# A change to a kernel

A Trainium2 kernel in raw Bass. Each change is traced through the code before it is run; then its result is given, and at the end why.

## The inputs

From the reference program:

~~~python
D_MODEL = 1024
BATCH = 1
SEQ = 512
DEPTH = 2
GRID_W = 64
CTX_LEN = 256
N_EVEN = (DEPTH + 1) // 2
N_ODD = DEPTH // 2
NORM_EPS = 1e-6
N_MOD = 6
SSD_WIDTH = D_MODEL
SSD_HEAD_DIM = 64
SSD_HEADS = SSD_WIDTH // SSD_HEAD_DIM
SSD_STATE = 128
SSD_GROUPS = 2
SSD_CONV = 3
SSD_CHUNK = 128
SSD_XBC = SSD_WIDTH + 2 * SSD_GROUPS * SSD_STATE
DT_PROJ_SCALE = 0.1
HY_WIDTH = D_MODEL
HY_SHORT = 3
HY_BANDS = 16
HY_EMB = 1 + 2 * HY_BANDS
HY_FFN = 64
HY_FAST_DECAY = 0.3
HY_SLOW_DECAY = 1.5
HY_DECAY_TARGET = 1e-2
COL_XBC = SSD_WIDTH
COL_DT = COL_XBC + SSD_XBC
COL_HY = COL_DT + 2 * SSD_HEADS
IN_COLS = COL_HY + 3 * HY_WIDTH
MIX_WIDTH = SSD_WIDTH + HY_WIDTH
ATTN_HEAD_DIM = 64
ATTN_Q_HEADS = 16
ATTN_KV_HEADS = 4
ATTN_GROUP = ATTN_Q_HEADS // ATTN_KV_HEADS
ATTN_Q_WIDTH = ATTN_Q_HEADS * ATTN_HEAD_DIM
ATTN_KV_WIDTH = ATTN_KV_HEADS * ATTN_HEAD_DIM
QKV_COLS = ATTN_Q_WIDTH + 2 * ATTN_KV_WIDTH
ATTN_SCALE = ATTN_HEAD_DIM ** -0.5
WINDOW = 128
ATTN_BLOCK = 128
~~~

The reference program's inputs, by name, type and shape:

~~~text
x: float32 [1, 512, 1024]
c: float32 [1, 1024]
ctx: float32 [1, 256, 1024]
c_ctx: float32 [1024]
ada_w: float32 [2, 1024, 6144]
ada_b: float32 [2, 6144]
norm1_g: float32 [2, 1024]
norm2_g: float32 [2, 1024]
hy_in_w: float32 [1, 1024, 5664]
ssd_conv_w: float32 [1, 3, 1536]
ssd_conv_b: float32 [1, 1536]
ssd_dt_bias: float32 [1, 2, 16]
ssd_a_log: float32 [1, 2, 16]
ssd_d: float32 [1, 16]
ssd_norm_g: float32 [1, 1024]
hy_conv_w: float32 [1, 3, 3072]
hy_conv_b: float32 [1, 3072]
hy_w1: float32 [1, 33, 64]
hy_b1: float32 [1, 64]
hy_w2: float32 [1, 64, 64]
hy_b2: float32 [1, 64]
hy_w3: float32 [1, 64, 64]
hy_b3: float32 [1, 64]
hy_w4: float32 [1, 64, 2048]
hy_freq: float32 [1, 3, 64]
hy_bias: float32 [1, 1024]
hy_out_w: float32 [1, 2048, 1024]
attn_qkv_w: float32 [1, 1024, 1536]
attn_sinks: float32 [1, 16]
attn_out_w: float32 [1, 1024, 1024]
ffn_w_in: float32 [2, 1024, 5632]
ffn_w_out: float32 [2, 2816, 1024]
final_g: float32 [1024]
~~~

## The kernel

This version passes the check below. Parts that the changes do not touch are left out, as marked.

~~~python
import concourse.bass as bass
import numpy as np
from concourse import mybir
from contextlib import ExitStack
D = 1024
LAT, CTX = 512, 256
TOK = LAT + CTX
P = 128
KT = D // P
HEADS, HD, GROUPS, STATE = 16, 64, 2, 128
XBC_BLKS = (D + 2 * GROUPS * STATE) // P
HY_FFN, HY_BANDS = 64, 16
# ... lines 13 to 22 left out
FAR = 1.0e30
# ... lines 24 to 37 left out
IDENT, ONES, KGTJ, KLTJ, LE, GE, ROT = range(7)
# ... lines 39 to 62 left out
def plan():
    used, turn, out, last = [0, 0, 1], 0, [], None
    for kind, layer, _ in JOBS:
        n = job_blocks(kind)
        if n == 1 and kind != last:
# ... lines 68 to 75 left out
        last = kind
# ... lines 77 to 87 left out
def along(values, i):
    if isinstance(i, int):
# ... lines 90 to 93 left out
class Count:
# ... lines 95 to 104 left out
    def enter(self, i, per):
        self.i, self.per, self.base = i, per, self.n
        if not isinstance(i, int):
# ... lines 108 to 112 left out
def build_kernel(nc, A, out):
# ... lines 114 to 119 left out
    with ctx:
# ... lines 121 to 126 left out
        X = Xt[:, :].rearrange("p (k t) -> p k t", k=KT)
        hn_at = -(-nc.sbuf_base // 32) * 32
        HNt = sb("normed", [P, KT * TOK])
        w_at = -(-nc.sbuf_base // 32) * 32
        W = sb("weights", [P, SLOTS, JT, P])
        C = sb("consts", [P, 7, P])
        V = sb("vectors", [P, VEC_W])
        MOD = sb("mods", [P, 2, 48, 2])
        ROOTS = sb("filter_roots", [P, 32])
        MARK = sb("mark", [P, 2])
        GA = sb("gains", [P, 4, KT, 2])
        Tt = sb("temps", [P, 4 * TOK])
        r_at = -(-nc.sbuf_base // 32) * 32
        R = sb("phase", [P, 29184])
        wd_at = -(-nc.sbuf_base // 32) * 32
        WD = sb("w_dt", [P, KT, 32])
        spu_at = -(-nc.sbuf_base // 32) * 32
        SPU = sb("softplus_tmp", [P, 2, 192])
        def part(name, base, at, *dims):
            return nc.alloc_sbuf_tensor_at(name, [P, *dims], f32r, offset=base + 4 * at)
        WH = part("weights_hi", r_at, 26112, 2, HALF, P)
        WL = part("weights_lo", w_at, 0, SLOTS, JT, P)
        WDH, WDL = part("w_dt_hi", spu_at, 0, KT, 32), part("w_dt_lo", wd_at, 0, KT, 32)
        HNH0 = part("normed_first_hi", x_at, 0, KT, TOK)
        YGH = part("mixed_hi", r_at, 0, 2, KT, TOK)
        YGL = [part("ssd_lo", r_at, 18432, KT, TOK), part("hyena_lo", r_at, 12288, KT, TOK)]
        HNH = part("normed_hi", r_at, 16896, KT, TOK)
        HNL = part("normed_lo", hn_at, 0, KT, TOK)
        HIDH = part("hidden_hi", r_at, 0, FH, TOK)
# ... lines 156 to 162 stand in the diff
        HN = HNt[:, :].rearrange("p (k t) -> p k t", k=KT)
        T = Tt[:, :].rearrange("p (k t) -> p k t", k=4)
        def region(at, *dims):
            n = 1
            for d in dims:
                n *= d
            names = "abcd"[:len(dims)]
            ap = R[:, at:at + n]
            if len(dims) == 1:
                return ap
            return ap.rearrange(f"p ({' '.join(names)}) -> p {' '.join(names)}",
                                **{names[i]: dims[i] for i in range(1, len(dims))})
        def inside(base, at, *dims):
            n = 1
            for d in dims:
                n *= d
            names = "abcd"[:len(dims)]
            ap = base[:, at:at + n]
            if len(dims) == 1:
                return ap
            return ap.rearrange(f"p ({' '.join(names)}) -> p {' '.join(names)}",
                                **{names[i]: dims[i] for i in range(1, len(dims))})
        KS = region(0, 2, 6, D)
        UT = region(12288, 2, 6, 4, P)
        G = region(12288, KT, TOK)
        C4 = region(18432, 2, 1280)
        C3 = region(12288, 2, 1280)
        N4 = region(20992, 4, 512)
        US = [[region(23040, 512)] + [region(24064 + 512 * m, 512) for m in range(3)],
# ... lines 192 to 229 left out
        CBM = inside(HNt, 5632, 2, 2, P)
# ... lines 231 to 238 left out
        PS = ctx.enter_context(nc.psum_tensor("psum", [P, 8, 512], f32))
# ... lines 240 to 249 left out
        def dvec(name, base, i, step=1):
            at = i * step + (_cols[name] + base)
            return V[:, bass.ds(at, 1)] if not isinstance(at, int) else V[:, at:at + 1]
# ... lines 253 to 272 left out
        (fb_ready, mlp_mm, mlp_arg, mlp_red, mlp_sin,
# ... lines 274 to 277 left out
         rows_at, rows_split, nac_ready, s_seg, s_exp, s_mc, s_y, s_cb, s_cbm, s_e, s_eexp, s_z, s_ze, s_zadd,
# ... lines 279 to 283 left out
        def at_row(ap, k):
            return ap[:, bass.ds(k, 1), :].rearrange("p a b -> p (a b)")
# ... lines 286 to 341 left out
            def run(first, end, old):
                full = (end - first) // SLOTS
                def turn(i):
                    for r in range(SLOTS):
                        load([first + n * SLOTS + r for n in range(full)], i, old)
                loops(sp, full, turn)
                for g in range(first + full * SLOTS, end):
                    load([g], 0, old)
# ... lines 350 to 362 left out
        def _(pe):
            mm = pe.matmul
# ... lines 365 to 374 left out
            def tiles(gs, acc, b, n, rhs, segs, first, last, by_tile=None):
                s = gs[0] % SLOTS
                for k in range(n):
                    if by_tile:
                        by_tile[0](k)
                    st, en = first and k == 0, last and k == n - 1
                    high, low = rhs(k)
                    for lo, hi in segs:
                        mm(acc[:, lo:hi], WH[:, b, k, :], high[:, lo:hi], start=st, stop=False)
                        mm(acc[:, lo:hi], WL[:, s, HALF * b + k, :], high[:, lo:hi], start=False, stop=False)
                    if by_tile:
                        by_tile[1](k)
                    for lo, hi in segs:
                        ins = mm(acc[:, lo:hi], WH[:, b, k, :], low[:, lo:hi], start=False, stop=en)
# ... lines 389 to 403 left out
            def ada(gs, i):
                for part in range(2):
                    jobs = [g + part for g in gs]
                    s = jobs[0] % SLOTS
                    for b in range(2):
                        half_ready(jobs, i, b)
                        if part == b == 0 and not (len(gs) == 1 and PAIR[gs[0]] == 0):
                            pe.wait_ge(row_copied, along([PAIR[g] for g in gs], i))
                        for k in range(2):
                            rows = slice(64 * b + 32 * k, 64 * b + 32 * k + 32)
                            ins = mm(PS[rows, 6, :], CS[:, 4 * part + 2 * b + k, :],
                                     W[:, s, 8 * b + 4 * k:8 * b + 4 * k + 4, :].rearrange("p a c -> p (a c)"),
                                     start=part == 0, stop=part == 1)
                        ins.then_inc(blocks_done, 1)
            def flips(gs, i):
# ... lines 419 to 422 left out
                for q in range(4):
                    col = along([4 * JOBS[g][2] + 2 * q + 96 * JOBS[g][1] for g in gs], i)
                    dst = PS[:, 7, bass.ds(col, 2)] if not isinstance(col, int) else PS[:, 7, col:col + 2]
                    ins = mm(dst, row[:, q * P:q * P + P], vec("sel", 0, 2), start=True, stop=True)
# ... lines 427 to 430 left out
            def norm_sums(segs=SEGS):
                for k in range(KT):
                    pe.wait_ge(sq_ready, k + 1)
                    for a, b in segs:
                        ins = mm(NP[:, a:b], C[:, ONES, :], T[:, k % 2, a:b], start=k == 0, stop=k == KT - 1)
                    ins.then_inc(sq_mm, 1)
            def norm_sum(n, segs=SEGS):
                tiles = segs[-1][1] // P
                pe.wait_ge(sums_ready, n + 1)
                for t in range(tiles):
                    ins = mm(NS[:, 2 * t:2 * t + 2], T[:, 3, t * P:t * P + P], C[:, ONES, 0:2],
# ... lines 442 to 444 left out
                for t in range(tiles):
                    ins = mm(NP[:, t * P:t * P + P], RS[1][:, 2 * t:2 * t + 1].broadcast_to([P, P]),
                             C[:, IDENT, :], start=True, stop=True)
# ... lines 448 to 459 left out
            for layer in range(3):
                if layer:
                    pe.wait_ge(mlp_sin, layer)
                for a, b in SEGS:
                    if layer == 0:
                        ins = mm(PSF[0:64, a:b], W1S[0:HY_EMB, :], ZT[0:HY_EMB, a:b], start=True, stop=True)
                    else:
                        ins = mm(PSF[0:64, a:b], WS[0:64, layer - 1, :], HF[0:64, layer - 1, a:b],
# ... lines 468 to 472 left out
            for c in range(2):
                for t in range(6):
# ... lines 475 to 479 left out
                    for j in range(2):
                        ins = mm(PS[:, 2 * (n % 2) + j, :], HF[0:64, 2, t * P:t * P + P],
# ... lines 482 to 485 left out
                def filter_roots():
# ... lines 487 to 490 left out
                    for q in range(8):
                        ins = mm(PS[:, 4, 2 * q:2 * q + 2], SSA[:, q // 4, P * (q % 4):P * (q % 4) + P],
                                 C[:, ONES, 0:2], start=True, stop=True)
                    ins.then_inc(kg_ssq, 1)
                    pe.wait_ge(kg_root, c + 1)
                    for q in range(8):
                        ins = mm(PSF[0:1, 2048 + P * q:2048 + P * q + P], KR[:, 2 * q:2 * q + 1], C[:, IDENT, :],
# ... lines 498 to 501 left out
                for m in range(6):
# ... lines 503 to 510 left out
                    for odd in range(2):
                        ts = (2 * odd, 2 * odd + 1) if f < 2 else (4 + odd,)
                        for t in ts:
                            o = (t * 256 + f * P) if f < 2 else (1024 + (t - 4) * P)
                            ins = mm(PS[:, 2 * (n % 2) + odd, :], C3[:, j, o:o + P], SD[:, j, t, :],
# ... lines 516 to 524 left out
            def transposes_u(i, first=False):
# ... lines 526 to 532 left out
                for t in range(6):
                    tile = lat[:, t // 2, P * (t % 2):P * (t % 2) + P] if t < 4 else ctx_[:, t - 4, :]
                    ins = pe.transpose(TP[:, t * P:t * P + P], tile, C[:, IDENT, :])
                ins.then_inc(tp_mm, 1)
            def spectrum(c, f, j, bank):
                for odd in range(2):
                    ts = (2 * odd, 2 * odd + 1) if f < 2 else (4 + odd,)
                    for t in ts:
                        o = (t * 256 + f * P) if f < 2 else (1024 + (t - 4) * P)
                        ins = mm(PS[:, bank + odd, :], C4[:, j, o:o + P],
# ... lines 543 to 572 left out
            def inverse(j):
# ... lines 574 to 581 left out
                for lat in (True, False):
                    n = 256 if lat else P
                    for odd in range(2):
                        at = (0 if lat else LAT) + odd * n
                        fs = (0, 1) if lat else (4,)
                        for f in fs:
                            o = (f * 512 if lat else 1024) + odd * n
                            up = f + 2 if lat else 5
                            mm(TP[:, at:at + n], KS[:, odd, f, rows], C4[:, 0, o:o + n], start=f == fs[0], stop=False)
                            ins = mm(TP[:, at:at + n], KS[:, odd, up, rows], C4[:, 1, o:o + n], start=False,
# ... lines 592 to 618 left out
            for k in range(KT):
                for w, moved in ((WDH, HNH0), (WDL, HNH0), (WDH, HNL)):
                    for a, b in SEGS:
                        ins = mm(TP[0:32, a:b], w[:, k, :], moved[:, k, a:b],
# ... lines 623 to 625 left out
            for t in range(6):
                ins = mm(PS[:, 4, 32 * t:32 * t + 32], T[0:32, 0, t * P:t * P + P], C[0:32, IDENT, 0:32],
                         start=True, stop=True)
            ins.then_inc(dt_tok, 1)
            def transposes_x(blk):
# ... lines 631 to 635 left out
                for t in range(6):
                    ins = pe.transpose(TP[:, t * P:t * P + P], XBC[:, blk, t * P:t * P + P], C[:, IDENT, :])
                ins.then_inc(xt_mm, 1)
            for n in range(6):
                two_blocks([AT["xbc"] + n], 0, hn, between=(lambda: flips([AT["xbc"] - 2], 0)) if n == 0 else
                           None if n == 5 else (lambda: transposes_x(2 * n - 2)))
                if n == 5:
                    pe.wait_ge(nac_ready, 1)
                    pe.wait_ge(mods_b, 1)
                    for t in range(6):
                        for q in range(2):
                            ins = mm(NP[32 * q:32 * q + 32, t * P:t * P + P], NAC[:, 32 * t:32 * t + 32], C[:, IDENT, :],
# ... lines 648 to 650 left out
                if n:
                    transposes_x(2 * n - 1)
                if n == 2:
                    pe.wait_ge(dt_a, 1)
                    for d in range(2):
                        mm(PS[:, 6, 192 * 0 + 96 * d:96 * d + 96].rearrange("p (t h) -> p t h", t=6),
                           C[:, KGTJ if d == 0 else KLTJ, :], DTA[:, :, 16 * d:16 * d + 16], start=True, stop=True)
                    mm(PS[:, 6, 192:384], C[:, ONES, :], DTS[:, 192:384], start=True, stop=True)
                    for d in range(2):
                        ins = mm(PS[:, 7, 272:464].rearrange("p (t h) -> p t h", t=6)[:, :, 16 * d:16 * d + 16],
                                 C[:, LE if d == 0 else GE, :], DTA[:, :, 16 * d:16 * d + 16], start=True, stop=True)
                    ins.then_inc(dec_mm, 1)
            pe.wait_ge(xs_ready, 12)
            pe.wait_ge(dec_ready, 1)
            pe.wait_ge(mods_b, 1)
            pe.wait_ge(xt_copied, 10)
            for u in range(2):
                pe.wait_ge(pair_free[u], uses(u, AT["out0"]))
            def at_least(sem_, value):
                if not (isinstance(value, int) and value <= 0):
                    pe.wait_ge(sem_, value)
            def products_cb(s, d, t):
                pe.wait_ge(s_bst, s + 1)
                at_least(s_cbm, s)
                for g in range(2):
                    ins = mm(PS[:, 5, g * P:g * P + P], BST[d][:, g, :],
                             XBC[:, 10 + g, bass.ds(t * P, P)], start=True, stop=True)
                ins.then_inc(s_cb, 1)
# ... lines 679 to 690 stand in the diff
                for h in range(HEADS):
                    k, e = divmod(h, 2)
                    c = 16 * d + h
                    ins = mm(PS[64 * e:64 * e + 64, 2 + k // 4, P * (k % 4):P * (k % 4) + P],
                             PICK[0:64, c:c + 1].bitcast(f32).broadcast_to([64, 64]),
                             ACR[0:64, bass.ds(t * P, P)].bitcast(f32), start=True, stop=True)
                ins.then_inc(s_e, 1)
            def carried(s, d, t, half):
                at_least(s_yadd, s * 2 + (half - 1))
                at_least(s_stf, s * 2 + (half - 3))
                for k in range(4):
                    ins = mm(PS[:, 6 + half, k * P:k * P + P], HST[:, d, 512 * half + P * k:512 * half + P * k + P],
                             XBC[:, 10 + half, bass.ds(t * P, P)], start=True, stop=True)
                ins.then_inc(s_z, 1)
            def heads(s, d, b):
                if b == 0:
                    pe.wait_ge(s_xdt, s + 1)
                if b in (0, 2):
                    pe.wait_ge(s_ze, s * 2 + (b // 2 + 1))
                pe.wait_ge(s_mc, s * 4 + (b + 1))
                r = b % 2
                for h in range(4 * b, 4 * b + 4):
                    hh = h - 4 * b
                    acc = PSF[64 * (h % 2):64 * (h % 2) + 64, 3072 + P * (h // 2):3072 + P * (h // 2) + P]
                    ins = mm(acc, XDT[d][:, 64 * h:64 * h + 64], LB[:, r, hh * P:hh * P + P], start=True, stop=True)
                ins.then_inc(s_y, 1)
            def states(s, d, g):
                if g == 0:
                    pe.wait_ge(s_xde, s + 1)
                at_least(s_stf, s * 2 + g)
                mm(PS[:, 4, :], BST[d][:, 2 + g, :], XDE[:, 512 * g:512 * g + 512], start=True, stop=True) \
                    .then_inc(s_st, 1)
            def turn(s0, chunks, last):
                for d in range(2):
                    s = s0 + d
                    t, after = chunks[d + 1], chunks[d + 2]
                    more = not (last and d == 1)
                    before = (not (isinstance(s, int) and s == 0)) and not (last and d == 1)
# ... lines 729 to 745 left out
                    if not last:
# ... lines 747 to 765 left out
            def res_block(name, rhs, segs=SEGS, by_tile=None, skip=0):
                def body(gs, i, r):
                    if isinstance(r, int) and r < skip:
                        return
                    one_block(gs, i, rhs, segs, by_tile if len(gs) == 1 and isinstance(r, int) and r == 0 else None)
# ... lines 771 to 773 left out
            def feed_forward(layer, n, segs):
                norm_sum(n, segs)
                for half in range(2):
                    name = f"{layer}{half}"
                    def up(gs, i, r):
                        ready = half == 0 and isinstance(r, int) and r == 0
# ... lines 780 to 788 left out
            def rotated(b, n):
# ... lines 790 to 792 left out
                mm(PS[:, 6, :], C[:, ROT, :], T[:, b, 0:LAT], start=True, stop=True).then_inc(q_rot, 1)
# ... lines 794 to 799 left out
            for t in range(6):
                acc = PSF[:, 2048 + 256 * t:2048 + 256 * t + 256] if t < 4 else PS[:, 7, 256 * (t - 4):256 * (t - 3)]
                for k in range(KT):
# ... lines 803 to 805 left out
                    mm(acc, h, wh, start=k == 0, stop=False)
                    prev = mm(acc, h, wl, start=False, stop=False)
                    ins = mm(acc, l, wh, start=False, stop=k == KT - 1)
# ... lines 809 to 816 left out
            def score_pair(p):
# ... lines 818 to 820 left out
                for c, (at0, at1, key) in enumerate(cuts):
                    for e in range(2):
# ... lines 823 to 825 left out
                        ins = mm(PSF[:, 1024 * e + at0:1024 * e + at1], QT[rows, 2 * g + j, b * P:b * P + P],
# ... lines 827 to 829 left out
            def flip(n):
# ... lines 831 to 834 left out
                for t in range(nl + 2):
                    ins = pe.transpose(PSF[:, 2048 + t * P:2048 + t * P + P],
                                       EX[:, n % 4, 1 + t * P:1 + t * P + P], C[:, IDENT, :])
                ins.then_inc(at_pt, 1)
            def values(item, part):
                _, g, b, _, _, lo, nl = unit(4 * item)
                nt = nl + 2
                if part == 0:
# ... lines 843 to 846 left out
                for t in range(0, 2) if part == 0 else range(2, nt):
                    kt = lo + t if t < nl else 4 + t - nl
                    for e in range(2):
                        heads_e = PT[item % 2].rearrange("p (j e) c -> p j e c", e=2)[:, :, e, t * P:t * P + P]
                        ins = mm(PS[64 * e:64 * e + 64, 6, 0:256].rearrange("p (j c) -> p j c", j=2),
                                 VT[:, kt, 64 * g:64 * g + 64], heads_e, start=t == 0, stop=t == nt - 1)
                if part:
                    ins.then_inc(at_pv, 1)
            def spread_sums(item):
# ... lines 856 to 858 left out
                for h in range(4):
                    j, e = divmod(h, 2)
                    ins = mm(PS[64 * e:64 * e + 64, 7, j * P:j * P + P],
                             REC[:, 4 * item + h:4 * item + h + 1].broadcast_to([P, 64]), C[:, IDENT, :],
# ... lines 863 to 886 left out
        def _(act):
# ... lines 888 to 899 left out
            act.dma_start(C[:, :, :], A["const"].rearrange("p (a b) -> p a b", a=7)).then_inc(c_in, 16)
            act.dma_start(WIN[:, :, :], A["window"][:, 0, :, :]).then_inc(win_in, 16)
            act.dma_start(BB[:, :], A["hy_bias"][0:1, 0:512].broadcast_to([P, 512])).then_inc(bias_in, 16)
# ... lines 903 to 908 left out
            def copy_row(gs, i):
# ... lines 910 to 913 left out
                run(ROWS[PAIR[gs[-1]] >= 8], PS[:, 6, :], ACT.Copy).then_inc(row_copied, 1)
# ... lines 915 to 924 left out
            for c in range(2):
# ... lines 926 to 937 left out
                for m in range(6):
# ... lines 939 to 947 left out
                    run(KS[:, j, f + 2 if f < 2 else 5, 512 * c:512 * c + 512], PS[:, 2 * (n % 2), :], ACT.Copy) \
# ... lines 949 to 954 left out
            def high_parts(muls, segs=SEGS, high=HNH):
                lo, hi = segs[0][0], segs[-1][1]
                for k in range(KT):
                    act.wait_ge(n_mul, muls + k + 1)
                    run(high[:, k, lo:hi], HN[:, k, lo:hi], ACT.Copy).then_inc(hn_hi, 1)
# ... lines 960 to 982 left out
            def copy_u(i):
                act.wait_ge(tp_mm, i + 1)
                apart()
                run(UT[:, i // 4, :, i % 4, :], TP.rearrange("p (t c) -> p t c", t=6), ACT.Copy).then_inc(tp_copied, 1)
            def spectrum_even(m, v, bank):
# ... lines 988 to 990 left out
                run(v[2 if m % 2 else 3], PS[:, bank, :], ACT.Copy).then_inc(u_even, 1)
# ... lines 992 to 1017 left out
            run(T[0:32, 0, :], TP[0:32, :], ACT.Copy).then_inc(dt_rows, 1)
            def copy_x(blk):
# ... lines 1020 to 1024 left out
                run(dst, TP.rearrange("p (t c) -> p t c", t=6), ACT.Copy).then_inc(xt_copied, 1)
            def x_by_token(k):
                copy_x(k)
                if k < KT:
                    run(XBC[:, k, :], XBC[:, k, :], ACT.Copy, scale=vec("dskip", k)).then_inc(dx_ready, 1)
# ... lines 1030 to 1033 left out
            for n in range(6):
                g = AT["xbc"] + n
                for b in range(2):
                    blk = 2 * n + b
                    def free():
                        if blk < 2:
                            act.wait_ge(g_ready, 8)
                    if blk >= 2:
                        act.wait_ge(xs_ready, blk - 1)
                    conv_first([g], 0, b, "scw", "scb", lambda nm: dvec(nm, (12 if nm == "scw" else 0), blk), T[:, b, :], free)
                    if b == 0 and 0 < n < 5:
                        x_by_token(2 * n - 2)
                for b in range(2):
                    blk = 2 * n + b
                    read([g], 0, b, act)
                    run(XBC[:, blk, :], T[:, b, :], ACT.Silu).then_inc(xs_ready, 1)
                if n:
                    if n == 5:
                        x_by_token(8)
                    x_by_token(2 * n - 1)
                if n == 3:
                    act.wait_ge(dec_mm, 1)
                    run(DEC, PS[:, 6, 0:384], ACT.Exp).then_inc(dec_ready, 1)
                    run(NAC, PS[:, 7, 272:464], ACT.Copy, scale=-1.0).then_inc(nac_ready, 1)
            act.wait_ge(blocks_done, 2 * G0)
            act.dma_start(X[:, :, :], A["xT"]).then_inc(x_in, 16)
            def place_b(s, d, t):
                if not (isinstance(s, int) and s < 2):
                    act.wait_ge(s_st, s * 2 - 2)
                    apart()
# ... lines 1064 to 1074 stand in the diff
                    act.wait_ge(s_zadd, s * 2)
                run(EB, PSF[:, 1024:2048], ACT.Exp).then_inc(s_eexp, 1)
            def turn(s0, chunks, last):
                for d in range(2):
                    s, t = s0 + d, chunks[d + 1]
                    for b in range(4):
                        if b == 3 and not (last and d == 1):
                            place_b(s + 1, 1 - d, chunks[d + 2])
                        act.wait_ge(s_seg, s * 4 + (b + 1))
                        if not (isinstance(s, int) and s == 0 and b < 2):
                            act.wait_ge(s_y, s * 4 + (b - 1))
                        r = b % 2
                        for h in range(4):
                            ins = run(LB[:, r, h * P:h * P + P], PS[:, r, h * P:h * P + P], ACT.Exp,
# ... lines 1089 to 1101 stand in the diff
                run(YGH[:, 1, k, :], G[:, k, :], ACT.Copy).then_inc(mix_hi, 1)
            for k in range(KT):
                act.wait_ge(yz_ready, k + 1)
                if k >= 2:
                    act.wait_ge(sq_mm, k - 1)
                run(T[:, k % 2, :], XBC[:, k, :], ACT.Square).then_inc(sq_ready, 1)
            act.wait_ge(sq_mm, KT)
            run(T[:, 2, :], NP, ACT.Sqrt, scale=1.0 / D, bias=vec("eps", 0)).then_inc(n_sqrt, 1)
            for k in range(KT):
                act.wait_ge(n_mul, KT + k + 1)
                run(YGH[:, 0, k, :], XBC[:, k, :], ACT.Copy).then_inc(mix_hi, 1)
            def feed_forward(layer, n, segs):
                sqrt_table()
                act.wait_ge(n_summed, n + 1)
                root(segs)
                high_parts(KT * (n + 1), segs)
                lo, hi = segs[0][0], segs[-1][1]
                for half in range(2):
                    name = f"up{layer}{half}"
                    done = FH * (2 * layer + half)
                    def up(gs, i, r):
                        act.wait_ge(blocks_done, along([2 * g + 1 for g in gs], i))
                        act.wait_ge(pair_free[1], along([PLAN[g][1][1] for g in gs], i))
                        run(T[:, 0, lo:hi], pair(0)[:, lo:hi], ACT.Silu).then_inc(pair_free[0], 1)
                        read(gs, i, 1, act)
                        apart()
                        run(at_row(HIDH, r)[:, lo:hi], T[:, 1, lo:hi], ACT.Copy).then_inc(hid_hi, 1)
                    job_turns(act, name, FH, up, peel=1)
            feed_forward(0, 1, SEGS)
# ... lines 1131 to 1134 left out
            for n in range(5):
                g = AT["qkv"] + n
                w = LAT if n < 4 else TOK
                for b in range(2):
# ... lines 1139 to 1142 left out
                    run(T[:, b, 0:w], pair(b)[:, 0:w], ACT.Copy).then_inc(pair_free[b], 1)
            g = AT["qkv"] + 5
            act.wait_ge(blocks_done, 2 * g + 2)
            run(VT[:, 0:4, :], PSF[:, 2048:3072].rearrange("p (t c) -> p t c", t=4), ACT.Copy).then_inc(v_done, 1)
            act.wait_ge(blocks_done, 2 * g + 2)
            run(VT[:, 4:6, :], PS[:, 7, :].rearrange("p (t c) -> p t c", t=2), ACT.Copy).then_inc(v_done, 1)
# ... lines 1149 to 1157 left out
            def keys_even(n):
# ... lines 1159 to 1163 left out
                run(PT[item % 2][:, 2 * j, 0:w], PSF[:, 2048:2048 + w], ACT.Copy).then_inc(at_even, 1)
            def sums_copy(item):
# ... lines 1166 to 1168 left out
                run(RBS, PS[:, 7, 0:256], ACT.Copy).then_inc(at_rbs, 1)
            def out_high(item):
                g, b = divmod(item, 4)
                act.wait_ge(at_o, item + 1)
                run(OTH[:, 2 * g:2 * g + 2, b * P:b * P + P], OF.rearrange("p (j c) -> p j c", j=2), ACT.Copy) \
# ... lines 1174 to 1191 left out
        def _(dve):
            ch = Count(dve, v_ch)
            TS, TT, STT = dve.tensor_scalar, dve.tensor_tensor, dve.scalar_tensor_tensor
# ... lines 1195 to 1201 left out
            for layer in range(3):
                dve.wait_ge(mlp_arg, layer + 1)
                h, q = HF[0:64, layer, :], T[0:64, 0, :]
                ch.link(TS(q, h, 1.0 / (2 * float(np.pi)), MAGIC, ALU.mult, ALU.add))
                ch.link(TS(q, q, MAGIC, None, ALU.subtract))
                ch.link(STT(h, q, -TWO_PI_HI, h, ALU.mult, ALU.add))
                ch.link(STT(h, q, -TWO_PI_LO, h, ALU.mult, ALU.add))
                TS(h, h, PI_IN, -PI_IN, ALU.min, ALU.max).then_inc(mlp_red, 1)
            def mods(layer, lo, hi):
                ab = V[:, _cols["ada_b"] + 48 * layer + lo:_cols["ada_b"] + 48 * layer + hi]
                return TT(MOD[:, layer, lo:hi, :], MODP[:, layer, lo:hi, :],
                          ab.unsqueeze(2).broadcast_to([P, hi - lo, 2]), ALU.add)
            def gains(which, layer, m, name):
                g = vec(name, 8 * layer, 8).unsqueeze(2).broadcast_to([P, KT, 2])
                return STT(GA[:, which, :, :], MOD[:, layer, 8 * m:8 * m + 8, :], 1.0, g, ALU.add, ALU.mult)
# ... lines 1217 to 1220 left out
            for c in range(2):
# ... lines 1222 to 1237 left out
                for m in range(6):
                    j, f = 1 - m // 3, m % 3
                    if m == 2:
                        dve.wait_ge(kg_root, c + 1)
                        ch.link(dve.reciprocal(INVL[c], KR.rearrange("p (q w) -> p q w", w=2)[:, :, 0]))
                        TS(INVL[c][:, 0:4], INVL[c][:, 0:4], 1.0 / LAT, None, ALU.mult)
                        TS(INVL[c][:, 4:8], INVL[c][:, 4:8], 1.0 / CTX, None, ALU.mult).then_inc(inv_ready, 1)
# ... lines 1245 to 1263 left out
            def norm(n, which=None, layer=0, shift=0, segs=SEGS, last=False):
# ... lines 1265 to 1269 left out
                for k in range(KT):
                    if last:
                        STT(HN[:, k, lo:hi], X[:, k, lo:hi], vec("fin", k), NP[:, lo:hi], ALU.mult, ALU.mult) \
# ... lines 1273 to 1275 left out
                    for j, (a, b) in enumerate(segs):
                        ins = TS(HN[:, k, a:b], HN[:, k, a:b], GA[:, which, k, j:j + 1],
# ... lines 1278 to 1300 left out
            def conv(gs, i, b, wname, n, blk, count, dst=None):
# ... lines 1302 to 1304 left out
                for w, shift in ((w0, -1), (w2, 1)):
                    for j, (lo, hi) in enumerate(SEGS):
                        a, e = (lo + 1, hi) if shift < 0 else (lo, hi - 1)
                        ins = STT(t[:, a:e], p[:, a + shift:e + shift], w, t[:, a:e], ALU.mult, ALU.add)
# ... lines 1309 to 1316 left out
            def spectrum_products(n, v):
# ... lines 1318 to 1323 left out
                both = lambda x: x.unsqueeze(1).broadcast_to([P, 2, 512])
# ... lines 1325 to 1343 left out
            def gate(j):
                dve.wait_ge(inv_mm, j + 1)
                for seg, (lo, hi) in enumerate(SEGS):
# ... lines 1347 to 1349 left out
                    ins = STT(g, turned, INVL[j // 4][:, q:q + 1], g, ALU.mult, ALU.mult)
# ... lines 1351 to 1374 left out
            dve.wait_ge(dt_tok, 1)
            raw, e, q = SPT, SPU[:, 1, :], SPU[:, 0, :]
            ch.link(TT(raw.rearrange("p (t h) -> p t h", t=6), PS[:, 4, 0:192].rearrange("p (t h) -> p t h", t=6),
                       vec("dtb", 0, 32).unsqueeze(1).broadcast_to([P, 6, 32]), ALU.add))
            STT(q, raw, -1.0, raw, ALU.mult, ALU.max).then_inc(dta_raw, 1)
            dve.wait_ge(sp_exp, 2)
            s2, r = DTS[:, 0:192], DTS[:, 192:384]
            ch.link(TS(r, e, 2.0, None, ALU.add))
            ch.link(dve.reciprocal(r, r))
            ch.link(TT(e, e, r, ALU.mult))
            ch.link(TT(s2, e, e, ALU.mult))
            ch.link(TS(q, s2, 1.0 / 17, None, ALU.mult))
            for m in range(7, 0, -1):
                ch.link(STT(q, q, 1.0 / (2 * m + 1), s2, ALU.add, ALU.mult))
            ch.link(STT(q, q, 1.0, e, ALU.add, ALU.mult))
            ch.link(TS(raw, raw, 0.0, None, ALU.max))
            ch.link(STT(DTS[:, 0:192], q, 2.0, raw, ALU.mult, ALU.add))
            STT(DTA[:, :, :], DTP[:, :, :], -1.0, vec("alog", 0, 32).unsqueeze(1).broadcast_to([P, 6, 32]),
                ALU.mult, ALU.mult).then_inc(dt_a, 1)
            dve.wait_ge(flipped, 24)
            mods(0, 16, 48)
            mods(1, 16, 48).then_inc(mods_b, 1)
            dve.wait_ge(mods_b, 1)
            gains(1, 0, 4, "n2").then_inc(pair_free[2], 1)
            gains(2, 1, 1, "n1")
            gains(3, 1, 4, "n2").then_inc(gains_ready, 1)
            for n in range(6):
                for b in range(2):
                    if n < 5:
# ... lines 1404 to 1411 stand in the diff
            dve.wait_ge(rows_at, 1)
            ch.link(dve.tensor_copy(ACR[0:64, :], NP[0:64, :]))
            TT(ACR[32:64, :], NP[32:64, :], ACR[32:64, :].bitcast(f32), ALU.subtract).then_inc(rows_split, 1)
            dve.wait_ge(st_zero, 1)
            dve.wait_ge(dec_ready, 1)
            dve.wait_ge(xt_copied, 10)
# ... lines 1418 to 1430 stand in the diff
                e = EB[:, 512 * half:512 * half + 512]
                TT(e, e, PS[:, 6 + half, :], ALU.mult).then_inc(s_ze, 1)
            def add_y(s, t, half):
                dve.wait_ge(s_zadd, s * 2 + (half + 1))
                dve.wait_ge(s_y, s * 4 + (2 * half + 2))
                xs = XBC[:, 4 * half:4 * half + 4, bass.ds(t * P, P)]
                TT(xs, xs, PS[:, 6 + half, :].rearrange("p (k c) -> p k c", k=4), ALU.add).then_inc(s_yadd, 1)
            def add_state(s, d, g):
                if g == 0:
                    dve.wait_ge(s_decay, s + 1)
                dve.wait_ge(s_st, s * 2 + (g + 1))
                hg = HST[:, d, 512 * g:512 * g + 512]
                TT(hg, hg, PS[:, 4, :], ALU.add).then_inc(s_stf, 1)
            def turn(s0, chunks, last):
                for d in range(2):
                    s, told, t = s0 + d, chunks[d], chunks[d + 1]
                    before = not (isinstance(s, int) and s == 0)
                    weigh(s, d, 0)
                    if before:
                        add_y(s - 1, told, 1)
                        if not (last and d == 1):
                            add_state(s - 1, 1 - d, 0)
                    weigh(s, d, 1)
                    decay_carried(s, 1)
                    weigh(s, d, 2)
                    if before and not (last and d == 1):
                        add_state(s - 1, 1 - d, 1)
# ... lines 1458 to 1466 stand in the diff
            dve.wait_ge(s_yadd, 2 * STEPS)
            dve.wait_ge(s_bst, STEPS)
            for b in range(2):
                split_high([G0], 0, b)
            for k in range(KT):
                TT(XBC[:, k, :], XBC[:, k, :], Z[:, k, :], ALU.mult).then_inc(yz_ready, 1)
            dve.wait_ge(n_sqrt, 2)
            ch.link(dve.reciprocal(T[:, 3, :], T[:, 2, :]))
            for k in range(KT):
                STT(XBC[:, k, :], XBC[:, k, :], vec("sng", k), T[:, 3, :], ALU.mult, ALU.mult).then_inc(n_mul, 1)
            def column(layer, m, k, j):
                c = k * 1 + 8 * m if not isinstance(k, int) else k + 8 * m
                return MOD[:, layer, bass.ds(c, 1), j:j + 1].rearrange("p a b -> p (a b)")
            def res(name, layer, m, segs, squares=True):
                two = name == "out1"
                lo, hi = segs[0][0], segs[-1][1]
                if squares:
                    ch.link(dve.memset(T[:, 3, lo:hi], 0.0))
                def body(gs, i, r):
                    if not two:
                        next_high(gs, i, 0)
                    for b in range(2 if two else 1):
                        if two or b == 0:
                            next_high(gs, i, b if two else 1)
                        k = r if not two else 2 * r + b
                        if two:
                            dve.wait_ge(blocks_done, along([2 * g + 1 + b for g in gs], i))
                        u = PLAN[gs[0]][b][0]
# ... lines 1495 to 1497 left out
                        for j, (a, e) in enumerate(segs):
                            ins = STT(x[:, a:e], pair(u)[:, a:e], column(layer, m, k, j), x[:, a:e],
# ... lines 1500 to 1535 left out
            for m in range(10):
# ... lines 1537 to 1549 left out
                if m >= 8:
                    for g in range(2):
                        for half in range(2):
                            ins = TS(KD[64 * half:64 * half + 64, 2 * b + g, :],
# ... lines 1554 to 1556 left out
            TS(NSINK, vec("sink", 0, 16), -1.0, None, ALU.mult).then_inc(at_nsink, 1)
# ... lines 1558 to 1600 left out
            norm(5, segs=(SEGS[0],), last=True)
        @block.gpsimd
        def _(pool):
            TT = pool.tensor_tensor
# ... lines 1605 to 1624 left out
            pool.dma_start(BB[:, :], A["hy_bias"][0:1, 512:1024].broadcast_to([P, 512])).then_inc(bias2_in, 16)
# ... lines 1626 to 1705 left out
            def at(ap3, t):
                return ap3[:, bass.ds(t, 1), :].rearrange("p a b -> p (a b)")
            TOT = DEC[:, 192:384].rearrange("p (t h) -> p t h", t=6)
            XTF = region(6144, 6, D)
            def add_carried(s, t, half):
                pool.wait_ge(s_ze, s * 2 + (half + 1))
                xs = XBC[:, 4 * half:4 * half + 4, bass.ds(t * P, P)]
                TT(xs, xs, EB[:, 512 * half:512 * half + 512].rearrange("p (k c) -> p k c", k=4), ALU.add) \
                    .then_inc(s_zadd, 1)
            def scale_x(s, d, t):
                if not (isinstance(s, int) and s < 2):
                    pool.wait_ge(s_y, s * 4 - 4)
                    pool.wait_ge(s_xde, s - 1)
                TT(XDT[d].rearrange("p (h c) -> p h c", h=HEADS), at(XTF, t).rearrange("p (h c) -> p h c", h=HEADS),
                   at(DTP, t)[:, 16 * d:16 * d + 16].unsqueeze(2).broadcast_to([P, HEADS, HD]), ALU.mult) \
                    .then_inc(s_xdt, 1)
            def decay_state(s, d, t):
                pool.wait_ge(s_z, s * 2 + 2)
                h3 = HST[:, d, :].rearrange("p (h c) -> p h c", h=HEADS)
                TT(h3, h3, at(TOT, t)[:, 16 * d:16 * d + 16].unsqueeze(2).broadcast_to([P, HEADS, HD]),
                   ALU.mult).then_inc(s_decay, 1)
            def to_end(s, d, t):
                pool.wait_ge(s_xdt, s + 1)
                if not (isinstance(s, int) and s == 0):
                    pool.wait_ge(s_st, s * 2)
                dec = DEC[:, 96 * d:96 * d + 96].rearrange("p (t h) -> p t h", t=6)
                TT(XDE.rearrange("p (h c) -> p h c", h=HEADS), XDT[d].rearrange("p (h c) -> p h c", h=HEADS),
                   dec[:, bass.ds(t, 1), :].rearrange("p a b -> p (a b)").unsqueeze(2)
# ... lines 1734 to 1747 stand in the diff
            pool.wait_ge(dx_ready, KT)
            scale_x(0, 0, 4)
            add_carried(0, 4, 0)
            chunk_turns(pool, turn)
            low([G0], 0)
            for n in range(2 * KT):
                j, k = (1, n) if n < KT else (0, n - KT)
                src = (G if j else XBC)[:, k, :]
                pool.wait_ge(mix_hi, n + 1)
                TT(YGL[j][:, k, :], src, YGH[:, j, k, :].bitcast(f32), ALU.subtract).then_inc(mix_lo, 1)
            next_low("out0", 8, 2)
            def out_low(item):
                g, b = divmod(item, 4)
                pool.wait_ge(at_othi, item + 1)
                rows = slice(b * P, b * P + P)
                TT(OTL[:, 2 * g:2 * g + 2, rows], OF.rearrange("p (j c) -> p j c", j=2),
                   OTH[:, 2 * g:2 * g + 2, rows].bitcast(f32), ALU.subtract).then_inc(at_otlo, 1)
            def feed_forward(layer, n, segs):
                low_parts(n, segs)
                for half in range(2):
                    next_low(f"up{layer}{half}", FH, 1)
                    if layer == 1 and half == 1:
                        for r in range(7):
                            low([AT["down11"] + r + 1], 0)
                    else:
                        next_low(f"down{layer}{half}", 8)
            feed_forward(0, 1, SEGS)
            low_parts(2)
# ... lines 1776 to 1792 left out
def _constants():
# ... lines 1794 to 1796 left out
    c[:, IDENT] = K == J
    c[:, ONES] = 1
    c[:, KGTJ] = K > J
    c[:, KLTJ] = K < J
    c[:, LE] = K <= J
    c[:, GE] = K >= J
    for m in range(P):
        c[m + 16 if m % 32 < 16 else m - 16, ROT, m] = -1 if m % 32 < 16 else 1
    left, right, none = np.where(J >= K, 0, FAR), np.where(J <= K, 0, FAR), np.zeros((P, P))
# ... lines 1806 to 1922 left out
~~~

## The check

Each version is built for the chip and then run in the instruction-level simulator with its race detector on. The run must end, and the outputs must be finite and agree with the reference within bounds. A version can fail by a data race, a semaphore race, a deadlock, NaN or inf, wrong values, a read of memory that it has not written, or a refusal by the build. The simulator fills memory that was never written with NaN and refuses most reads of bytes that still belong to an earlier tile.

## Change 1, to the kernel above

~~~diff
--- before.py
+++ after.py
@@ -156,7 +156,6 @@
         HIDL = part("hidden_lo", r_at, FH * TOK, FH, TOK)
         spare1 = ((G0 + 1) % SLOTS) * JT * P
         ACR = part("decay_rows", hn_at, 0, TOK)
-        MASKS = part("masks", w_at, spare1 + 1024, 3, P)
         PICK = part("row_picks", w_at, spare1 + 1408, 32)
         OTH = part("attended_hi", hn_at, 0, KT, LAT)
         OTL = part("attended_lo", r_at, 16896, KT, LAT)
@@ -679,12 +678,10 @@
             def segs(s, d, t, b):
                 at_least(s_exp, s * 4 + (b - 1))
                 r = b % 2
-                mm(PS[:, r, :].rearrange("p (h c) -> p h c", h=4), MASKS[:, 0, :],
-                   MASKS[:, 1 + d, :].unsqueeze(1).broadcast_to([P, 4, P]), start=True, stop=False)
                 for h in range(4):
                     c = 16 * d + 4 * b + h
                     ins = mm(PS[:, r, h * P:h * P + P], PICK[0:64, c:c + 1].broadcast_to([64, P]),
-                             ACR[0:64, bass.ds(t * P, P)], start=False, stop=h == 3)
+                             ACR[0:64, bass.ds(t * P, P)], start=True, stop=True)
                 ins.then_inc(s_seg, 1)
             def spread_decay(s, d, t):
                 at_least(s_eexp, s)
@@ -1064,11 +1061,6 @@
                 run(BST[d][:, 0:2, :], XBC[:, 8:10, bass.ds(t * P, P)], ACT.Copy)
                 run(BST[d][:, 2:4, :], BT[:, bass.ds(t, 1), :, :].rearrange("p a b c -> p (a b) c"),
                     ACT.Copy).then_inc(s_bst, 1)
-            def keep_cb(s, d):
-                act.wait_ge(s_cb, s + 1)
-                if not (isinstance(s, int) and s < 2):
-                    act.wait_ge(s_mc, s * 4 - 4)
-                run(CBM[:, d, :, :], PS[:, 5, 0:256].rearrange("p (g c) -> p g c", g=2), ACT.Copy).then_inc(s_cbm, 1)
             def spread_exp(s):
                 act.wait_ge(s_e, s + 1)
                 if not (isinstance(s, int) and s == 0):
@@ -1089,13 +1081,11 @@
                                       bias=NAC[:, bass.ds(t * 32 + (16 * d + 4 * b + h), 1)])
                         ins.then_inc(s_exp, 1)
                     if not (last and d == 1):
-                        keep_cb(s + 1, 1 - d)
                         spread_exp(s + 1)
             act.wait_ge(xt_copied, 10)
             act.wait_ge(xs_ready, XBC_BLKS)
             spread_exp(0)
             place_b(0, 0, 4)
-            keep_cb(0, 0)
             chunk_turns(act, turn)
             act.wait_ge(s_xdt, STEPS)
             for k in range(KT):
@@ -1404,8 +1394,6 @@
                         next_high([AT["xbc"] + n], 0, b)
                     conv([AT["xbc"] + n], 0, b, "scw", 12, lambda nm, o: dvec(nm, o, 2 * n + b), 24 + 2 * n + b + 1)
             dve.wait_ge(blocks_done, 2 * G0)
-            TS(MASKS[:, 0, :], C[:, IDENT, :], -FAR, None, ALU.mult)
-            dve.tensor_copy(MASKS[:, 1:3, :], C[:, KGTJ:KLTJ + 1, :])
             for q in range(2):
                 rows = slice(32 * q, 32 * q + 32)
                 TS(PICK[rows, :], C[rows, IDENT, 32 * q:32 * q + 32], -1.0, None, ALU.mult)
@@ -1418,13 +1406,20 @@
             dve.wait_ge(dx_ready, KT)
             def at(ap3, t):
                 return ap3[:, bass.ds(t, 1), :].rearrange("p a b -> p (a b)")
+            def mask_cb(s, d):
+                dve.wait_ge(s_cb, s + 1)
+                if not (isinstance(s, int) and s < 2):
+                    dve.wait_ge(s_mc, s * 4 - 4)
+                TT(CBM[:, d, :, :], PS[:, 5, 0:256].rearrange("p (g c) -> p g c", g=2),
+                   C[:, LE if d == 0 else GE, :].unsqueeze(1).broadcast_to([P, 2, P]), ALU.mult).then_inc(s_cbm, 1)
             def weigh(s, d, b):
                 g, r = b // 2, b % 2
                 if b == 0:
                     dve.wait_ge(s_cbm, s + 1)
                 dve.wait_ge(s_exp, s * 4 + (b + 1))
                 l3 = LB[:, r, :].rearrange("p (h c) -> p h c", h=4)
-                TT(l3, l3, CBM[:, d, g, :].unsqueeze(1).broadcast_to([P, 4, P]), ALU.mult).then_inc(s_mc, 1)
+                STT(l3, l3, 1.0, CBM[:, d, g, :].unsqueeze(1).broadcast_to([P, 4, P]), ALU.min, ALU.mult) \
+                    .then_inc(s_mc, 1)
             def decay_carried(s, half):
                 dve.wait_ge(s_eexp, s + 1)
                 dve.wait_ge(s_z, s * 2 + (half + 1))
@@ -1458,9 +1453,12 @@
                     if before:
                         dve.wait_ge(s_yadd, s * 2)
                     add_y(s, t, 0)
+                    if not (last and d == 1):
+                        mask_cb(s + 1, 1 - d)
                     weigh(s, d, 3)
                     if not (last and d == 1):
                         decay_carried(s + 1, 0)
+            mask_cb(0, 0)
             decay_carried(0, 0)
             chunk_turns(dve, turn)
             add_y(STEPS - 1, 0, 1)
@@ -1734,14 +1732,13 @@
                    .broadcast_to([P, HEADS, HD]), ALU.mult).then_inc(s_xde, 1)
             def turn(s0, chunks, last):
                 for d in range(2):
-                    s, told = s0 + d, chunks[d]
-                    if not (isinstance(s, int) and s == 0) and not (last and d == 1):
-                        decay_state(s - 1, 1 - d, told)
+                    s, t = s0 + d, chunks[d + 1]
                     if not (last and d == 1):
                         scale_x(s + 1, 1 - d, chunks[d + 2])
-                    add_carried(s, chunks[d + 1], 1)
                     if not last:
-                        to_end(s, d, chunks[d + 1])
+                        decay_state(s, d, t)
+                        to_end(s, d, t)
+                    add_carried(s, t, 1)
                     if not (last and d == 1):
                         add_carried(s + 1, chunks[d + 2], 0)
             pool.wait_ge(xt_copied, 10)
~~~

### Trace

1. The hunks in order.
 - Parts: `MASKS` at `spare1 + 1024` goes; `PICK` at `spare1 + 1408` and `ACR` stay.
 - PE `segs`: the mask matmul into bank `r` goes; the four `PICK` x `ACR` matmuls become `start=True, stop=True`.
 - ACT: `keep_cb` and its two calls go (bank 5, `CBM`, `s_cb`, `s_mc`, `s_cbm`).
 - DVE: the two `MASKS` writes go. `mask_cb` is added, reading bank 5 and `C[:, LE/GE]`, writing `CBM` and incrementing `s_cbm`. `weigh` becomes an STT with `min` 1.0. Calls are `mask_cb(0, 0)` and `mask_cb(s + 1, 1 - d)` before `weigh(s, d, 3)`.
 - Pool `turn`: `decay_state` moves from the next turn to its own, `to_end` follows it, and `add_carried(s, t, 1)` comes last of the three.

2. `MASKS` removal. Its printed writers and its only printed reader all go. `PICK` is still written after `wait_ge(blocks_done, 2 * G0)`, followed by the linked `tensor_copy` and the `rows_split` increment. Nothing printed still names `MASKS`.

3. `segs`. Does a second `start=True` in the same bank destroy the first head's 128 columns? The Trainium skill's PSUM page says a first matmul clears written bits over the bank and quadrants, not data. Head 0 writes columns 0:128, head 1 writes 128:256, and so on, and none accumulates later. The four results survive. Each matmul overwrites its own columns, so none needs the removed one.

4. Mask orientation. `CB` is `BST.T @ XBC`, so the partition is the source token K and the column is the target J. Direction 0 formerly added -FAR where K > J; now it multiplies by `LE`, K <= J. Direction 1 formerly masked K < J; now it keeps `GE`, K >= J. Each is the exact complement. `mask_cb(s + 1, 1 - d)` uses the next step's direction, which matches `weigh(s + 1, 1 - d, b)`. The diagonal is kept in both.

5. Overflow. Without -FAR, `Exp` in the masked triangle sees positive exponents over up to 128 tokens, perhaps above 88, giving inf in `LB`. Does inf meet the zero in `CBM`? `STT(l3, l3, 1.0, CBM..., ALU.min, ALU.mult)` applies min first: min(inf, 1) = 1, then 1 x 0 = 0. The kept triangle has decay exponents at or below zero up to rounding, so the clamp alters it only at rounding size. PE reads `LB` after `s_mc`, by which time it is finite. Any inf is confined to the interval between exp and weigh. The stated check requires finite outputs, which this preserves; an intermediate inf remains a small risk, since the input magnitudes are not printed.

6. Legality of the new operands. `mask_cb` has one PSUM input (bank 5) and one SBUF input (`C`), within the limit of one PSUM tensor input. `C` is loaded by DMA and used long before. The STT in `weigh` has two SBUF inputs, both starting at partition 0. The output shape [P, 4, 128] matches the broadcast `CBM`, and for `mask_cb` [P, 2, 128] matches bank 5's 256 columns.

7. Ordering on `CBM` and bank 5. For s = 0: `s_cb` >= 1, write `CBM[0]`, `s_cbm` = 1, and `weigh(0, 0, 0)` waits `s_cbm` >= 1. A middle case is `mask_cb(5, 1)`: `s_cb` >= 6 and `s_mc` >= 16, so step 3's four weighs, the last readers of `CBM[1]`, are done. `products_cb(6)` waits `s_cbm` >= 6 before rewriting bank 5. The last call is `mask_cb(11, 1)` from s = 10. That gives 12 increments, as before. The DVE read-after-write is guarded by `s_cbm`, which the DRAIN warning requires.

8. Prologue deadlock? DVE `mask_cb(0, 0)` needs `products_cb(0)`, which needs `s_bst` >= 1 from ACT `place_b(0)`, after `spread_exp(0)`, which needs only `s_e`. ACT formerly blocked on that same `s_cb` before any exp of its `turn`, so PE must issue `products_cb(0)` without needing one of those. Among printed waits, `s_ze` is needed only by `heads` and Pool's `add_carried`, and `heads` comes after `s_mc` anyway. No cycle.

9. Steady-state deadlock? DVE now waits `s_cb` >= s + 2 before `weigh(s, d, 3)`. `products_cb(s + 1)` needs `s_bst` >= s + 2. `place_b(s + 1)` runs on ACT before its exp of b = 3, after `s_y` >= 4s + 1 (heads 0) and `s_st` >= 2s. Those need `weigh(s, d, 0)` and `add_state(s - 1, 1 - d, 0)`, both earlier on DVE. If PE issued `products_cb(s + 1)` after `heads(s, d, 3)`, which waits `s_mc` >= 4s + 4, a cycle would exist. The order in PE's `turn` is left out. The old ACT wait after exp 3 allows either order. `place_b` sits before exp 3, which makes the operand available ahead of `heads(s, d, 3)`. The printed lines show no cycle, but this stays the main uncertainty. `heads(s, d, 2)` before it would be harmless, since `weigh(s, d, 2)` precedes `mask_cb`.

10. Pool `decay_state`. The old calls were for s - 1 with s = 1 to 10, so steps 0 to 9; the new ones run while `not last`, steps 0 to 9. The chunk was `chunks[d]` seen from the next step and is now `chunks[d + 1]` in its own step: the same chunk. Does it write `HST[d]` while PE reads it? `pool.wait_ge(s_z, s * 2 + 2)` covers both `carried` halves. Could `add_state(s - 2, d)` still be writing it? `carried(s, d, t, 1)` waits `s_stf` >= 2s - 2, which covers every add through step s - 2. `add_state(s - 1, 1 - d)` touches the other direction. `add_state(s, d, 0)` still waits `s_decay` >= s + 1. Ordered.

11. Pool cycle? For s = 4: `scale_x(5)` needs `s_y` >= 16; `decay_state(4)` needs `s_z` >= 10, that is `carried(4, 1)`, needing `s_yadd` >= 8 from `add_y(3, 1)`. That needs `s_zadd` >= 8, supplied by Pool's preceding turn. `to_end(4)` needs `s_st` >= 8, whose second product waits `s_stf` >= 7, from `add_state(3, 1, 0)`, with `s_decay` >= 4 already given. `add_carried(4, 1)` then gives `s_zadd` = 10, needed by `spread_exp(5)` and `add_y(4, 1)`, both later than everything the Pool waited for. No printed cycle.

12. `to_end` and buffers. It reads `XDT[d]` after `s_xdt` >= s + 1 and overwrites `XDE` only after `s_st` >= 2s. `scale_x(s + 1)` writes the other direction's `XDT`, whose step s - 1 readers are covered by `s_y` >= 4s and `s_xde` >= s. The order of `s_zadd` increments stays half 0, half 1, so `EB` reuse through `s_zadd` >= 2(s + 1) holds. In the last turn, both `decay_state` and `to_end` are skipped.

13. Weighing. Mask algebra, counts and every printed hazard close. The riskiest new access is DVE reading bank 5 and refilling `CBM`, closed by `dve.wait_ge(s_cb, s + 1)` and PE's `at_least(s_cbm, s)`. What remains is the unprinted PE position of `products_cb(s + 1)` against `heads(s, d, 3)`, and a transient inf clamped by `ALU.min`. The forecast is a pass.

Verdict before the run: it passes the check (chance of passing: 77 in 100).

### Result

The version produced NaN or inf.

~~~text
NonfiniteError: dt.float32@psum_set+256:[[4096, 128], [1, 128]]_acted has 244 nonfinite elements, 1.4892578125%
~~~

## Trying a fix

Step 5 found this fault and called it a small risk. `psum_set+256` is head 2 of bank 0, and 244 of its 128 x 128 activated values are nonfinite: ACT's `Exp` overflows before `weigh` can apply `min`. The exponent needs its clamp before `Exp`.

~~~diff
--- before.py
+++ after.py
@@ -161,4 +161,5 @@
         OTL = part("attended_lo", r_at, 16896, KT, LAT)
         HN = HNt[:, :].rearrange("p (k t) -> p k t", k=KT)
+        exponent_ready = ctx.enter_context(nc.semaphore())
         T = Tt[:, :].rearrange("p (k t) -> p k t", k=4)
         def region(at, *dims):
@@ -1052,5 +1053,5 @@
                     act.wait_ge(dec_mm, 1)
                     run(DEC, PS[:, 6, 0:384], ACT.Exp).then_inc(dec_ready, 1)
-                    run(NAC, PS[:, 7, 272:464], ACT.Copy, scale=-1.0).then_inc(nac_ready, 1)
+                    run(NAC, PS[:, 7, 272:464], ACT.Copy).then_inc(nac_ready, 1)
             act.wait_ge(blocks_done, 2 * G0)
             act.dma_start(X[:, :, :], A["xT"]).then_inc(x_in, 16)
@@ -1066,5 +1067,5 @@
                 if not (isinstance(s, int) and s == 0):
                     act.wait_ge(s_zadd, s * 2)
-                run(EB, PSF[:, 1024:2048], ACT.Exp).then_inc(s_eexp, 1)
+                run(EB, PSF[:, 1024:2048], ACT.Exp, scale=-1.0).then_inc(s_eexp, 1)
             def turn(s0, chunks, last):
                 for d in range(2):
@@ -1078,7 +1079,9 @@
                         r = b % 2
                         for h in range(4):
-                            ins = run(LB[:, r, h * P:h * P + P], PS[:, r, h * P:h * P + P], ACT.Exp,
+                            ins = run(PS[:, r, h * P:h * P + P], PS[:, r, h * P:h * P + P], ACT.Relu,
                                       bias=NAC[:, bass.ds(t * 32 + (16 * d + 4 * b + h), 1)])
-                        ins.then_inc(s_exp, 1)
+                        ins.then_inc(exponent_ready, 1)
+                        act.wait_ge(exponent_ready, s * 4 + (b + 1))
+                        run(LB[:, r, :], PS[:, r, :], ACT.Exp, scale=-1.0).then_inc(s_exp, 1)
                     if not (last and d == 1):
                         spread_exp(s + 1)
~~~

With `NAC` and hence `ACR` positive in sign, bank `r` plus the bias is the negated exponent. `Relu` clamps it at zero and `Exp` with scale -1 stays at or below one; `spread_exp` gets the same sign. `exponent_ready` orders the two passes, and `s_exp` still frees bank and `LB`. Risks are a left-out reader of `NAC`, the semaphore allocation, and step 9's unprinted PE order. The CB mask stays the only mask, so a pass is likelier than not. Chance of passing: 77 in 100.

The patched version passed the check.

The run confirms that clamping before `Exp` removes the nonfinite result, and that the change of sign through `NAC`, `ACR` and `spread_exp` agrees with the reference; the patched version was not run on a chip. In the reasoning before that run, "positive in sign" can only mean that the copy into `NAC` no longer negates: `NAC` and `ACR` now hold the decay sums themselves, which run downwards from zero where decay exponents are at or below zero. `s_exp` frees bank `r` for `segs` and tells `weigh` that `LB` is written; what frees `LB` for the next `Exp` is still ACT's wait on `s_y`. The patch cures the fault and keeps the change. It gives up one `Exp` per head for four `Relu` passes, a wait and one `Exp` per bank. The `ALU.min` in `weigh` is now redundant, though no run tested its removal.

## Why change 1 failed

The deciding rule comes from the check and its message: an activation's own result must be finite, even where a later instruction would discard it. Before the change the first matmul in `segs` protected these lines. It added -1e30 to the masked triangle ahead of `Exp`, which then gave 0.

On a chip min(inf, 1) = 1 and 1 x 0 = 0, by the code's arithmetic, so likely only the checker objects. That was not run.

The trace in hindsight. Step 5 quoted the requirement as "The stated check requires finite outputs, which this preserves; an intermediate inf remains a small risk". The check also lists "NaN or inf" as a failure of its own, and the run applied it to the activation's result.

The printed code pointed to the overflow: -FAR had been added before `ACT.Exp`, and the change placed `ALU.min` after it, a clamp that is of use where the exp can exceed 1. The input magnitudes are not printed, but decay summed over up to 127 tokens could pass 88.7, and step 5 itself said "perhaps above 88". Step 13 then made the transient inf a remainder beside PE's unprinted order.

The mask orientation of step 4 and the orderings of steps 7 and 10 hold. The patched version keeps `mask_cb` on DVE and the Pool order of steps 10 to 12, and it passed, so neither was the fault. The unprinted PE order that step 9 called the main uncertainty did no harm either.

To carry over. When a mask moves from before an exponential to after it, bound the exponent in the masked part and check the exp's own result for overflow, because a later clamp does not satisfy a check that covers intermediate values.
